# A change to a kernel

A Trainium2 kernel in raw Bass. Each change is traced through the code before it is run; then its result is given, and at the end why.

## The inputs

From the reference program:

~~~python
D_MODEL = 1024
BATCH = 1
SEQ = 256
DEPTH = 1
HEAD_DIM = 64
ROPE_DIM = HEAD_DIM // 4
ROPE_THETA = 500000.0
DIFF_HEADS = 4
DIFF_V_DIM = 2 * HEAD_DIM
NSA_HEADS = 8
NSA_KV_HEADS = 2
NSA_GROUP = NSA_HEADS // NSA_KV_HEADS
N_BRANCH = 3
CMP_BLOCK = 32
CMP_STRIDE = 16
CMP_HIDDEN = 4 * HEAD_DIM
SEL_BLOCK = 64
SEL_TOP_N = 16
WINDOW = 512
D_FF = 2816
Q_BLOCK = 128
SEL_Q_CHUNK = 64
MIX_WIDTH = DIFF_HEADS * DIFF_V_DIM + NSA_HEADS * HEAD_DIM
IN_SIZES = (DIFF_HEADS * 2 * HEAD_DIM, DIFF_HEADS * 2 * HEAD_DIM, DIFF_HEADS * DIFF_V_DIM,
            NSA_HEADS * HEAD_DIM) + (NSA_KV_HEADS * HEAD_DIM,) * 6 + (NSA_HEADS * N_BRANCH,)
IN_WIDTH = sum(IN_SIZES)
EPS = 1e-6
NEG_INF = -1e30
FORCE_SCORE = 1e9
DEPTH_2 = 2
ATTN_HEADS = 16
ATTN_KV_HEADS = 4
ATTN_GROUP = ATTN_HEADS // ATTN_KV_HEADS
ATTN_HEAD_DIM = 64
ATTN_Q_DIM = ATTN_HEADS * ATTN_HEAD_DIM
ATTN_KV_DIM = ATTN_KV_HEADS * ATTN_HEAD_DIM
ATTN_IN_DIM = ATTN_Q_DIM + 2 * ATTN_KV_DIM
WINDOW_2 = 128
def setup_inputs(seed=0):
    out = dict(first_inputs(seed))
    for name, value in second_inputs(seed + 1).items():
        if name != "x":
            out[name + "_2"] = value
    return out
def setup_inputs(seed=0):
    import zlib
    import numpy as np
    out = dict(_drawn_inputs(seed))
    spreads = {}
    factors = {'lambda_k1': 8.0,
     'lambda_q2': 8.0,
     'cmp_pe_k': 8.0,
     'attn_q_gain_2': 7.648,
     'attn_k_gain_2': 8.0,
     'gdn_norm_2': 3.486,
     'ffn_conv_b_2': 5.572,
     'attn_sinks_2': 8.0}
    for name, (base, spread) in spreads.items():
        noise = np.random.default_rng([zlib.crc32(name.encode()), seed]).standard_normal(out[name].shape)
        drawn = base * np.exp(spread * noise) if base else spread * noise
        out[name] = jnp.asarray(drawn.astype(out[name].dtype))
    for name, factor in factors.items():
        out[name] = (out[name] * factor).astype(out[name].dtype)
    return out
~~~

## The kernel

This version passes the check below. Parts that the changes do not touch are left out, as marked.

~~~python
from contextlib import ExitStack
import numpy as _np
import concourse.bass as bass
from concourse import mybir
SEQ, D = 256, 1024
ITEM = 2048
EPS = 1e-6
NEG = -1e30
MIX_Q_ORDER = [0, 4, 1, 5, 2, 6, 3, 7]
ATT_Q_ORDER = [8 * p + 4 * a + j for p in range(2) for j in range(4) for a in range(2)]
ATT_HEADS = [4 * g + h for g in range(4) for h in (0, 2, 1, 3)]
LEVELS = [32, 64]
PARAMS = {"gains": 56, "subln": 1, "gdn_norm": 1, "gdn_conv": 128, "ffn_conv": 144, "ffn_bias": 48, "a_log": 16,
          "dt_bias": 16, "pe": 32, "w2k": 256, "w2v": 128, "lambdas": 256, "qk_gain": 128, "sinks": 16, "small": 448}
CONSTS = {"ident": 128, "causal": 128, "before": 128, "upto": 128, "after": 128, "blocks": 128,
          "neg_eye": 32, "not_below": 32, "cmp_valid": 32, "own_head": 8, "spread": 128, "rope": 32, "inv_freq": 8,
          "ones": 128}
COUNTS = [("ff1", 33), ("mix_in", 15), ("mix_out", 4), ("ff2", 33), ("att_in", 6), ("att_out", 4),
          ("glu1", 36), ("gdn_qkv", 16), ("gdn_z", 8), ("gdn_out", 8), ("glu2", 36)]
FIRST, N_ITEMS = {}, 0
for _name, _n in COUNTS:
    FIRST[_name] = N_ITEMS
    N_ITEMS += _n
FFNS = {"ff1": (22, False, 0), "ff2": (22, False, 22), "glu1": (24, True, 44), "glu2": (24, True, 68)}
TURNS = ["ff1", "mix_out", "att_out", "gdn_out0", "gdn_out1"]
NORMS = ["ff1", "mix_in", "ff2", "att_in", "glu1", "gdn_qkv", "glu2"]
BEHIND = {"ff1": "mix_in", "ff2": "att_in"}
HALVED = ["mix_in", "ff2", "att_in", "glu1", "gdn_qkv", "glu2"]
SCALED_ROWS = ["ff1", "ff2", "glu1", "gdn_qkv", "glu2"]
WHOLE = [(0, 0), (0, 1), (1, 0), (1, 1)]
EARLY = [(0, 0), (1, 0), (0, 1), (1, 1)]
# ... lines 32 to 37 stand in the diff
Z_GATE_AT = [6, 9, 13, 20, 25]
Z_SPLIT_AT = [7, 11, 14, 22, 30]
MIX_ORDER = [9, 0, 1, 2, 3, 11, 12, 13, 14, 4, 5, 6, 7, 8, 10]
ATT_ORDER = [4, 0, 1, 2, 3, 5]
TURN_AT = [3, 4, 5, 6, 10, 11, 12]
def two_blocks(nc, ins, out):
    f32, f32r, bf16 = mybir.dt.float32, mybir.dt.float32r, mybir.dt.bfloat16
    ALU, ACT, AX = mybir.AluOpType, mybir.ActivationFunctionType, mybir.AxisListType
    ctx = ExitStack()
    with ctx:
        def sb(name, shape, dt=f32):
            return ctx.enter_context(nc.sbuf_tensor(name, shape, dt))
        def sem(name):
            return ctx.enter_context(nc.semaphore(name))
        raw = sb("raw", [128, 3, ITEM])
        w_hi = sb("w_hi", [128, 3, ITEM], f32r)
        w_lo = sb("w_lo", [128, 3, ITEM], f32r)
# ... lines 55 to 66 left out
        con = sb("con", [128, sum(CONSTS.values())])
# ... lines 68 to 80 left out
        def C(name):
            return columns(con, CONSTS, name)
# ... lines 83 to 87 left out
        ident = C("ident")
        gains = P("gains").rearrange("p (n k) -> p n k", k=8)
        bank = [ctx.enter_context(nc.psum_tensor(f"bank{i}", [128, 512], f32)) for i in range(8)]
        used = [0]
        def room(*shape):
            n = 1
            for s in shape:
                n *= s
            at = used[0]
            used[0] += n
            assert used[0] <= 15872, used[0]
            flat = arena[:, at:at + n]
            if len(shape) == 1:
                return flat
            names = "abcd"[:len(shape)]
            sizes = {c: s for c, s in zip(names[1:], shape[1:])}
            return flat.rearrange(f"p ({' '.join(names)}) -> p {' '.join(names)}", **sizes)
        used[0] = 0
# ... lines 106 to 111 stand in the diff
        expo = room(3, 512)
        expoT = room(2, 512)
        shared_at = used[0]
        rot = room(4, 224)
        used[0] = shared_at
        v_pad = room(2, 2, 320)
        blockT = expo[:, 0:2, :].rearrange("p a (g c) -> p a g c", g=2)
        hidden = room(4, 32)
        hidden2 = room(4, 32)
        kc_diag = room(2, 16)
        v_cmp = room(128)
        v_diag = room(8, 64)
        cmp_s = room(2, 8, 16)
        mixed = room(1024)
        c_expT = room(2, 128)
        c_sums = expoT
        c_mask = room(2, 16)
        used[0] = 0
        qkv = room(2, 4096)
        qkT = room(16, SEQ)
        g_work = room(5, 512)
# ... lines 133 to 135 left out
        g_spare = room(2, 512)
# ... lines 137 to 198 left out
        par_loaded, con_loaded = sem("par_loaded"), sem("con_loaded")
        post_gain_loaded, stored = sem("post_gain_loaded"), sem("stored")
        w_hi_done, w_lo_done, item_done = sem("w_hi_done"), sem("w_lo_done"), sem("item_done")
        dve_step, act_step, pool_step = sem("dve_step"), sem("act_step"), sem("pool_step")
        x_ready, x_half, y_half = sem("x_ready"), sem("x_half"), sem("y_half")
        squares_ready, variance_ready, rstd_ready = sem("squares_ready"), sem("variance_ready"), sem("rstd_ready")
        rows_ready, turned, turned_hi, turned_lo = sem("rows_ready"), sem("turned"), sem("turned_hi"), sem("turned_lo")
# ... lines 206 to 211 stand in the diff
        setup_hi, setup_done = sem("setup_hi"), sem("setup_done")
        copied = sem("copied")
        keys_zeroed, v_padded = sem("keys_zeroed"), sem("v_padded")
        heads_ready, heads_turned, heads_copied = sem("heads_ready"), sem("heads_turned"), sem("heads_copied")
        head_squares, head_sums, head_normed = sem("head_squares"), sem("head_sums"), sem("head_normed")
        small_product, small_copied = sem("small_product"), sem("small_copied")
# ... lines 218 to 249 left out
        HEADS = {"mix_in": [], "att_in": []}
# ... lines 251 to 262 left out
        UNITS = {name: [n for n, (t, h0, _) in enumerate(groups) if name == "att_in" or h0 >= 4]
# ... lines 264 to 288 left out
        def turn(name):
            return 4 * TURNS.index(name)
        def halves(name, t, k=0):
            return 8 * HALVED.index(name) + 4 * t + k // 2
        def scaled(name, t, h):
            return 4 * SCALED_ROWS.index(name) + 2 * t + h + 1
# ... lines 295 to 315 left out
        def _(sp):
            sp.dma_start(x[:, 0, :], ins["x"][0:128, :]).then_inc(x_loaded[0], 16)
            sp.dma_start(x[:, 1, :], ins["x"][128:256, :]).then_inc(x_loaded[1], 16)
            sp.dma_start(con[:, 0:128], ins["consts"][:, 0:128]).then_inc(con_loaded, 16)
# ... lines 320 to 323 left out
            sp.wait_ge(con_loaded, 16)
            sp.dma_start(con[:, 128:], ins["consts"][:, 128:]).then_inc(con_loaded, 16)
            with sp.Fori(1, N_ITEMS // 3) as r:
                for s in range(3):
                    sp.wait_ge(w_lo_done, 3 * r + s - 2)
                    item = ins["weights"][bass.ds(3 * r + s, 1), :, :]
                    sp.dma_start(raw[:, s, :], item.rearrange("a p n -> p (a n)")).then_inc(slot_loaded[s], 16)
            for i in range(N_ITEMS // 3 * 3, N_ITEMS):
                sp.wait_ge(w_lo_done, i - 2)
# ... lines 333 to 338 left out
        def _(pe):
            def exact(to, w, left, start, stop, moving_w=False):
                w_parts, l_parts = w, left
                pairs = [(w_parts[0], l_parts[0]), (w_parts[0], l_parts[1]), (w_parts[1], l_parts[0])]
                for n, (a, b) in enumerate(pairs):
                    lhsT, rhs = (b, a) if moving_w else (a, b)
                    last = nc.tensor.matmul(to, lhsT, rhs, start=start and n == 0, stop=stop and n == 2)
                return last
            def weights(i, a, b):
                return w_hi[:, i % 3, a:b], w_lo[:, i % 3, a:b]
            def left(k, a=0, b=SEQ):
# ... lines 350 to 359 stand in the diff
                    return nc.tensor.transpose(to, source[:, t, 128 * k:128 * k + 128], ident)
                for t in range(2):
                    for k in range(8):
                        if k % 4 == 0:
                            pe.wait_ge(rows_ready, scaled(name, t, k // 4))
                        last = turn(t, k)
                        if t == 1 and k % 2:
                            last.then_inc(turned, 1)
            def turn_half(name, t):
                if name in RAW_POWERS:
                    pe.wait_ge(x_ready, 2 * NORMS.index(name) + t - 1)
                for k in range(8):
                    if name not in RAW_POWERS and k % 4 == 0:
                        pe.wait_ge(rows_ready, scaled(name, t, k // 4))
                    if t == 1 and k == 4:
                        pe.wait_ge(half_lo, halves(name, 0, 2) + 1)
                    rows = x if name in RAW_POWERS else xn
# ... lines 377 to 382 stand in the diff
                    pe.wait_ge(o_normed, j // 2 + 1)
                else:
                    pe.wait_ge(o_last, 1)
                if j in (4, 5):
                    pe.wait_ge(turned_lo, turn("gdn_out0") + j - 1)
                if j == 3:
# ... lines 389 to 391 left out
                for k in range(2):
                    for t in range(2):
                        rows = slice(2048 + 128 * (2 * j + k), 2176 + 128 * (2 * j + k))
                        last = nc.tensor.transpose(turned_bank(name, at)[:, 256 * k + 128 * t:256 * k + 128 * t + 128],
                                                   qkv[:, t, rows], ident)
                last.then_inc(turned, 1)
# ... lines 398 to 410 stand in the diff
                    to = bank[4 + f % 4]
                    for part in range(2):
# ... lines 413 to 422 stand in the diff
                def down_rows(m, i, t):
                    for h in range(2):
                        for j in range(2):
                            f = 2 * m + j
                            last = exact(bank[2 * t + h][:, :], weights(i, 1024 * j + 512 * h, 1024 * j + 512 * h + 512),
                                         left(8 + f % 4, 128 * t, 128 * t + 128), f == 0, f == n_tiles - 1, True)
# ... lines 429 to 431 left out
                def down(m, i, q):
                    pe.wait_ge(w_lo_done, i + 1 + 6 * q)
# ... lines 434 to 440 left out
                    if name in BEHIND and final:
                        down_rows(m - 1, i - 1, 1).then_inc(item_done, 1)
                    down_rows(m, i, 1).then_inc(item_done, 1)
                ffn_order(pe, name, tile, down)
            def project_small(a, b):
                for kk in range(8):
                    last = exact(bank[7][0:b - a, 0:SEQ], (ws_hi[:, kk, a:b], ws_lo[:, kk, a:b]), left(kk),
                                 kk == 0, kk == 7)
                last.then_inc(small_product, 1)
            def turn_small(n, use):
                pe.wait_ge(small_copied, use + 1)
                for t in range(2):
                    last = nc.tensor.transpose(bank[7][:, 32 * t:32 * t + n], small_T[0:n, 128 * t:128 * t + 128],
                                               ident[0:n, 0:n])
                last.then_inc(gates_ready, 1)
            def project_out(name, behind, halves=1):
                parts = 2 * halves
                def part_rows(h, q, t):
                    i = FIRST[name] + parts * h + q
                    pe.wait_ge(w_lo_done, i + 1)
                    for n in range(4):
                        kk = 4 * q + n
                        if behind in TURNED_EARLY and (h, q, t, n) == (1, parts - 1, 1, 2):
                            turn_half(behind, 0)
                        if h == 0 and halves == 1 and t == 0 and kk % 2 == 0:
                            pe.wait_ge(turned_lo, turn(name) + kk // 2 + 1)
                        if h == 0 and halves == 1 and t == 1 and kk == 0:
                            pe.wait_ge(turned_lo, turn(name) + 3)
                        if h == 0 and halves == 2 and n == 0 and t == 0:
                            pe.wait_ge(turned_lo, turn("gdn_out0") + 2 * q + 2)
                        if q == 0 and halves == 2 and n == 0 and t == 0 and h == 0:
                            pe.wait_ge(r_read_scaled, 4)
                        if q == 0 and halves == 2 and n == 0 and t == 0 and h == 1:
                            pe.wait_ge(r_out_read, 8)
                        last = exact(bank[2 * t + h][:, :], weights(i, 512 * n, 512 * n + 512),
                                     left(kk, 128 * t, 128 * t + 128), kk == 0, kk == 8 * halves - 1, True)
                    return last
                for h in range(2):
                    for q in range(parts - 2 * h):
                        part_rows(h, q, 0)
                        part_rows(h, q, 1).then_inc(item_done, 1)
                        if h == 0 and halves == 2 and q < 2:
                            turn_gated(4 + 2 * q)
                            turn_gated(5 + 2 * q)
                part_rows(1, parts - 2, 0)
                part_rows(1, parts - 1, 0).then_inc(y_done, 1)
                part_rows(1, parts - 2, 1).then_inc(item_done, 1)
                part_rows(1, parts - 1, 1).then_inc(item_done, 1)
            def turn_heads(layer, b, to):
# ... lines 490 to 494 left out
                for j in range(2):
                    for t in range(2):
                        at = 128 * (2 * block + j)
                        last = nc.tensor.transpose(bank[to[b % len(to)]][:, 256 * j + 128 * t:256 * j + 128 * t + 128],
                                                   proj[:, t, at:at + 128], ident)
                last.then_inc(heads_turned, 1)
            def project_rows(i, n, t):
                for kk in range(8):
                    last = exact(bank[4 + n % 3][:, 256 * t:256 * t + 256],
                                 weights(i, 256 * kk, 256 * kk + 256), left(kk, 128 * t, 128 * t + 128),
                                 kk == 0, kk == 7, True)
                return last
            def project_block(i, n, count_before):
                pe.wait_ge(w_lo_done, i + 1)
# ... lines 509 to 511 left out
                last.then_inc(item_done, 1)
            def project_early(name, n, t):
                i = FIRST[name] + n
                pe.wait_ge(w_lo_done, i + 1)
                for kk in range(8):
                    if n == 0 and kk % 2 == 0:
                        pe.wait_ge(half_lo, halves(name, t, kk) + 1)
                    last = exact(bank[4 + n % 3][:, 256 * t:256 * t + 256],
                                 weights(i, 256 * kk, 256 * kk + 256), left(kk, 128 * t, 128 * t + 128),
                                 kk == 0, kk == 7, True)
                if t == 1:
                    last.then_inc(item_done, 1)
            def first_rows(name):
                turn_half(name, 0)
                project_early(name, 0, 0)
                project_early(name, 1, 0)
                turn_half(name, 1)
                project_early(name, 2, 0)
            def scores(layer, n):
# ... lines 531 to 538 left out
                for c in range(count):
                    q, k, half_of, _, _, _ = HEADS[layer][h0 + c]
# ... lines 541 to 545 left out
            def attention(layer):
                groups, base, units, u_base = GROUPS[layer], GROUPS_BEFORE[layer], UNITS[layer], UNITS_BEFORE[layer]
                def turn_expo(u):
# ... lines 549 to 552 left out
                    for b in range(4):
                        last = nc.tensor.transpose(bank[6][:, 128 * b:128 * b + 128],
                                                   expo[:, n % 3, 128 * b:128 * b + 128], ident)
                    last.then_inc(expo_turned, 1)
                def values(u):
                    t, h0, count = groups[units[u]]
                    pe.wait_ge(expoT_ready, u_base + u + 1)
                    if layer == "mix_in" and h0 < 8:
                        for c in range(count):
                            _, _, _, v, _, head = HEADS[layer][h0 + c]
# ... lines 563 to 572 left out
                    for c in range(0, count, 2):
                        _, _, _, v, b, head = HEADS[layer][h0 + c]
# ... lines 575 to 586 left out
                for n in range(len(groups)):
# ... lines 588 to 595 left out
                    if layer == "mix_in" and n == 14:
                        for t in range(2):
                            pe.wait_ge(diff_normed, t + 1)
                        for j in range(2):
                            for k in (2 * j, 2 * j + 1):
                                for t in range(2):
                                    at = 256 * (k % 2) + 128 * t
                                    last = nc.tensor.transpose(bank[j][:, at:at + 128],
                                                               xn[:, t, 128 * k:128 * k + 128], ident)
                            last.then_inc(diff_turned, 1)
                values(len(units) - 1)
            def mixer_projection():
                first_rows("mix_in")
                for p, b in enumerate(MIX_ORDER):
# ... lines 610 to 612 left out
                    elif p == 14:
                        pe.wait_ge(heads_copied, 7)
                        scores("mix_in", 0)
                        pe.wait_ge(w_lo_done, i + 1)
# ... lines 617 to 619 left out
                        project_rows(i, 10, 1).then_inc(item_done, 1)
                    elif b < 11:
                        project_block(i, projections(p), 0)
                    else:
                        kv, part = (b - 11) // 2, (b - 11) % 2
                        pe.wait_ge(w_lo_done, i + 1)
                        pe.wait_ge(c_blocks, kv + 1)
                        for k in range(8):
                            last = exact(bank[kv][0:30, 0:256], weights(i, 256 * k, 256 * k + 256),
                                         (c_block(hT_hi, kv)[:, 8 * part + k, 0:30],
                                          c_block(hT_lo, kv)[:, 8 * part + k, 0:30]),
                                         part == 0 and k == 0, part == 1 and k == 7, True)
                        last.then_inc(item_done, 1)
                    if p == 1:
                        project_small(0, 24)
                        pe.wait_ge(c_twice, 1)
                        for kv in range(2):
                            for g in range(2):
                                for t in range(2):
                                    at = 512 * t + 256 * kv + 128 * g
                                    last = nc.tensor.transpose(
                                        bank[kv][:, 256 * g + 128 * t:256 * g + 128 * t + 128],
                                        mixed[:, at:at + 128], ident)
# ... lines 643 to 647 left out
                    if p in TURN_AT:
                        turn_heads("mix_in", TURN_AT.index(p), [7])
                    if p == 9:
                        pe.wait_ge(c_rows, 2)
                        for kv in range(2):
                            for h in range(2):
                                at = 512 + 256 * kv + 128 * h
                                last = nc.tensor.transpose(bank[2][:, 64 * kv + 32 * h:64 * kv + 32 * h + 30],
                                                           mixed[0:30, at:at + 128], ident[0:30, 0:30])
# ... lines 657 to 672 left out
                    if p == 14:
                        for t in range(2):
                            pe.wait_ge(c_probs, t + 1)
                            last = nc.tensor.transpose(bank[2][:, 128 * t:128 * t + 128],
                                                       cmp_s[:, t].rearrange("p h c -> p (h c)"), ident)
# ... lines 678 to 698 left out
            def attention_projection():
# ... lines 700 to 707 left out
                pe.wait_ge(w_lo_done, i + 1)
# ... lines 709 to 711 left out
                project_rows(i, 5, 1).then_inc(item_done, 1)
# ... lines 713 to 722 left out
            def z_part(n):
                for c in range(z_chunks[0], z_chunks[0] + n):
                    i, t, kk = c // 16, c % 16 // 8, c % 8
                    if c % 16 == 0:
                        pe.wait_ge(w_lo_done, FIRST["gdn_z"] + i + 1)
# ... lines 728 to 731 left out
                    last = exact(bank[3 + 4 * (i % 2)][:, 256 * t:256 * t + 256],
                                 weights(FIRST["gdn_z"] + i, 256 * kk, 256 * kk + 256),
                                 left(kk, 128 * t, 128 * t + 128), kk == 0, kk == 7, True)
                    if c % 16 == 15:
                        last.then_inc(item_done, 1)
                z_chunks[0] += n
            def convolved():
                def rows(j):
# ... lines 740 to 742 left out
                    for t in range(2):
                        for n in range(2):
                            last = nc.tensor.transpose(bank[j % 3][:, 256 * t + 128 * n:256 * t + 128 * n + 128],
                                                       g_conv[j % 3][:, 256 * n + 128 * t:256 * n + 128 * t + 128],
                                                       ident)
                    last.then_inc(g_rows_turned, 1)
                def back(j):
# ... lines 750 to 752 left out
                    for n in range(2):
                        for t in range(2):
                            at = 128 * (2 * j + n)
                            last = nc.tensor.transpose(
                                bank[3 + 4 * (j % 2)][:, 256 * n + 128 * t:256 * n + 128 * t + 128],
                                qkv[:, t, at:at + 128], ident)
                    last.then_inc(g_qk_turned, 1)
                def block_args():
                    pe.wait_ge(g_qk_copied, 8)
                    pe.wait_ge(a_masks, 1)
                    for t in range(2):
# ... lines 764 to 767 left out
                        nc.tensor.matmul(to[:, :], ident, spread(decay_sum[:, t, :], 32), start=False, stop=True)\
# ... lines 769 to 775 left out
                                rows_of = qkT[:, 8 + k, at:at + 32]
                                last = nc.tensor.matmul(bank[5][32 * q:32 * q + 32, 256 * t + 32 * k:256 * t + 32 * k + 32],
                                                        rows_of, rows_of, start=True, stop=True)
                    last.then_inc(a_grams, 1)
                def channels(k):
                    pe.wait_ge(w_lo_done, FIRST["gdn_qkv"] + k + 1)
                    if k >= 3:
# ... lines 783 to 801 stand in the diff
                        pe.wait_ge(g_decay, 1)
                        for t in range(2):
                            nc.tensor.matmul(bank[7][:, 16 * t:16 * t + 16], C("upto"), decay[:, t, :],
                                             start=True, stop=True)
                        nc.tensor.matmul(bank[7][:, 32:48], C("ones"), decay[:, 0, :], start=True, stop=True)\
                            .then_inc(g_sums, 1)
                    if k >= 2:
# ... lines 809 to 985 left out
            pe.wait_ge(con_loaded, 16)
# ... lines 987 to 990 left out
            project_out("mix_out", "ff2")
            ffn("ff2")
            attention_projection()
            attention("att_in")
            project_out("att_out", "glu1")
            ffn("glu1")
# ... lines 997 to 1006 left out
            project_out("gdn_out", "glu2", 2)
            ffn("glu2")
        @block.scalar
        def _(act):
# ... lines 1011 to 1015 left out
            def split(i, r=0):
                if i >= N_ITEMS:
                    return
                act.wait_ge(slot_loaded[i % 3], 16 * (i // 3 + 1) + 16 * r)
                if i >= 3:
                    act.wait_ge(item_done, i - 2 + 3 * r)
                nc.scalar.activation(w_hi[:, i % 3, :], raw[:, i % 3, :], ACT.Copy).then_inc(w_hi_done, 1)
            def turn_out(name, scale, banks=range(4)):
                hi = hT_hi if name == "gdn_out1" else aT_hi
                for j in banks:
# ... lines 1026 to 1034 left out
                    for k in range(0, 2, step):
                        last = nc.scalar.activation(
                            hi[:, 2 * j + k:2 * j + k + step, :].rearrange("p a c -> p (a c)"),
                            source[:, 256 * k:256 * (k + step)], ACT.Copy, scale=scale(2 * j + k))
                    last.then_inc(turned_hi, 1)
            def norm_squares(name):
                n = NORMS.index(name)
# ... lines 1042 to 1048 left out
            def pre_norm(name):
                norm_squares(name)
                n = NORMS.index(name)
# ... lines 1052 to 1059 left out
            def ffn(name):
                n_tiles, conv, f0 = FFNS[name]
                if name not in HALVED:
                    pre_norm(name)
                def tile(f, i, q):
                    gate = bank[4 + f % 4][:, 0:256]
                    act.wait_ge(item_done, i + 1 + 6 * q)
                    tanh_of = gate
                    if conv:
                        tap = P("ffn_conv")[:, 72 * (name == "glu2"):72 * (name == "glu2") + 72]
                        bias = P("ffn_bias")[:, 24 * (name == "glu2"):24 * (name == "glu2") + 24]
# ... lines 1071 to 1081 left out
                    nc.scalar.activation(hT_hi[:, f % 4, :], f_hid[:, f % 2, :], ACT.Copy).then_inc(hid_hi, 1)
# ... lines 1083 to 1092 left out
            def results_done(name, t):
                if t == 0:
                    act.wait_ge(y_done, RESULTS.index(name) + 1)
                else:
                    act.wait_ge(item_done, FIRST[name] + dict(COUNTS)[name])
# ... lines 1098 to 1102 left out
            def turn_half(name, t, tiles=range(8)):
                n = NORMS.index(name)
                for k in tiles:
                    if k % 2 == 0:
                        act.wait_ge(half_turned, halves(name, t, k) + 1)
                    last = nc.scalar.activation(aT_hi[:, k, 128 * t:128 * t + 128], half_bank(t, k), ACT.Copy,
                                                scale=gains[:, n, k:k + 1])
                    if k % 2:
                        last.then_inc(half_hi, 1)
            def row_squares(name, t):
                act.wait_ge(x_ready, 2 * NORMS.index(name) + t - 1)
                nc.scalar.activation(xn[:, t, :], x[:, t, :], ACT.Square, accum_out=sumsq[:, t:t + 1])\
                    .then_inc(squares_ready, 1)
            def into_halves(result, name):
                post_squares(result, (0,))
                split(FIRST[name] + 1)
                turn_half(name, 0)
                post_squares(result, (1,))
                split(FIRST[name] + 2)
                turn_half(name, 1)
                row_squares(name, 0)
                row_squares(name, 1)
            def half_squares(name, t, h):
                if h == 0:
                    act.wait_ge(x_half, 2 * HALF_ADDED.index(name) + t + 1)
                else:
                    act.wait_ge(x_ready, 2 * NORMS.index(name) + t - 1)
# ... lines 1130 to 1132 left out
            def result_squares(name, t, h):
                if h == 0:
                    act.wait_ge(item_done, FIRST[name] + 2)
                else:
                    results_done(name, t)
                nc.scalar.activation(xn[:, t, 512 * h:512 * h + 512], bank[2 * t + h][:, :], ACT.Square,
                                     accum_out=sumsq[:, 2 * t + h:2 * t + h + 1]).then_inc(y_squares, 1)
            def normed_halves(result, name):
                result_squares(result, 0, 0)
                result_squares(result, 1, 0)
# ... lines 1143 to 1156 stand in the diff
                if name != "gdn_qkv":
                    split(FIRST[name] + 1)
                before = 2 if name == "gdn_qkv" else 8
                turn_half(name, 0, range(before))
# ... lines 1161 to 1166 stand in the diff
                act.wait_ge(rstd_ready, RAW_POWERS[layer])
                for t in range(2):
                    last = nc.scalar.activation(proj[:, t, 256 * block:256 * block + 256],
                                                bank[4 + n % 3][:, 256 * t:256 * t + 256], ACT.Copy,
                                                scale=row_rstd[:, t:t + 1])
                last.then_inc(copied, 1)
            def copy_heads(layer, b, banks):
# ... lines 1174 to 1180 left out
                else:
                    at = 2 * ATT_ORDER[b] if layer == "att_in" else 2 * b if b < 2 else 2 * b - 4
                    nc.scalar.activation(heads[:, at:at + 2, :], source, ACT.Copy, scale=scales[b])\
# ... lines 1184 to 1186 left out
                nc.scalar.activation(to[0][0:64], source[0:64], ACT.Copy, scale=scales[b])
                nc.scalar.activation(to[1][64:128], source[64:128], ACT.Copy, scale=scales[b])\
                    .then_inc(heads_copied, 1)
            def mixer_projection():
                for p, b in enumerate(MIX_ORDER):
# ... lines 1192 to 1198 left out
                    if p == 1:
                        for kv in range(2):
                            act.wait_ge(c_turned, kv + 1)
                            rows = bank[kv][:, :].rearrange("p (g c) -> p g c", g=2)
                            nc.scalar.activation(blockT[0:64, kv, :, :], rows[0:64, :, :], ACT.Copy)
                            nc.scalar.activation(blockT[64:128, kv, :, 0:255], rows[64:128, :, 1:256], ACT.Copy)\
# ... lines 1205 to 1212 left out
                    if p in TURN_AT:
                        copy_heads("mix_in", TURN_AT.index(p), [7])
# ... lines 1215 to 1265 left out
            def attention(layer):
                groups, base, units, u_base = GROUPS[layer], GROUPS_BEFORE[layer], UNITS[layer], UNITS_BEFORE[layer]
                exponentials(layer, 2)
                for n in range(len(groups)):
                    if n in units:
                        u = units.index(n)
# ... lines 1272 to 1274 left out
                        nc.scalar.activation(expoT[:, u % 2, :], bank[6][:, :], ACT.Copy)\
# ... lines 1276 to 1282 left out
            def convolved():
                taps = P("gdn_conv").rearrange("p (f t) -> p f t", t=4)
                for k in range(16):
                    act.wait_ge(item_done, FIRST["gdn_qkv"] + k + 1)
                    if k >= 3:
                        act.wait_ge(g_rows_turned, k - 2)
                    for n in range(2):
                        last = nc.scalar.activation(g_conv[k % 3][:, 256 * n:256 * n + 256],
                                                    bank[4 + k % 3][:, 256 * n:256 * n + 256], ACT.Copy,
                                                    scale=taps[:, 2 * k + n, 3:4])
                    last.then_inc(g_scaled, 1)
                    split(FIRST["gdn_qkv"] + k + 3)
# ... lines 1295 to 1318 left out
            def rows_out(j):
                act.wait_ge(g_rows_turned, j + 1)
                nc.scalar.activation(qkv[:, :, 256 * j:256 * j + 256],
                                     bank[j % 3][:, :].rearrange("p (t c) -> p t c", t=2), ACT.Copy, scale=0.5)\
# ... lines 1323 to 1329 left out
            def heads_back(j):
                act.wait_ge(g_qk_turned, j + 1)
                nc.scalar.activation(qkT[:, 2 * j:2 * j + 2, :],
                                     bank[3 + 4 * (j % 2)][:, :].rearrange("p (j c) -> p j c", j=2), ACT.Copy)\
# ... lines 1334 to 1340 left out
            def z_gate(i):
                act.wait_ge(item_done, FIRST["gdn_z"] + i + 1)
# ... lines 1343 to 1357 left out
            def prod_32(b, t):
                act.wait_ge(d_prod, 4 * b + t + 1)
                for a in (32, 96):
                    last = nc.scalar.activation(prod[t][0][a:a + 32, 0:128], bank[4 * t][a:a + 32, 0:128], ACT.Copy)
                last.then_inc(d_prod_copied, 1)
            def prod_64(b, t):
                act.wait_ge(d_prod, 4 * b + 2 + t + 1)
                nc.scalar.activation(prod[t][1][64:128, 0:256], bank[4 * t][64:128, 0:256], ACT.Copy)\
                    .then_inc(d_prod_copied, 1)
            def new_out(b, t):
# ... lines 1368 to 1370 left out
                nc.scalar.activation(recurrent(b)[0][t], bank[2 + 4 * t][:, :], ACT.Copy).then_inc(r_new_copied, 1)
            def state_out(b):
# ... lines 1373 to 1375 left out
                nc.scalar.activation(recurrent(b)[1], bank[3][:, :], ACT.Copy).then_inc(r_state_copied, 1)
# ... lines 1377 to 1405 left out
            def set_up():
                act.wait_ge(par_loaded, 32)
                nc.scalar.activation(ws_hi[:, :, :], P("small").rearrange("p (k c) -> p k c", c=56), ACT.Copy)\
# ... lines 1409 to 1422 left out
            normed_halves("mix_out", "ff2")
            ffn("ff2")
            into_halves("ff2", "att_in")
# ... lines 1426 to 1430 left out
            plain_halves("glu1")
            ffn("glu1")
            plain_halves("gdn_qkv")
# ... lines 1434 to 1451 left out
            plain_halves("glu2")
            ffn("glu2")
        @block.gpsimd
        def _(pool):
# ... lines 1456 to 1544 left out
            nc.gpsimd.tensor_copy(masks[:, 1, :].rearrange("p (h c) -> p h c", h=4), spread(C("after"), 4, 1))
# ... lines 1546 to 1577 left out
        def _(dve):
# ... lines 1579 to 1583 left out
            def split(i, r=0):
                if i >= N_ITEMS:
                    return
                dve.wait_ge(w_hi_done, i + 1 + 3 * r)
                nc.vector.tensor_tensor(w_lo[:, i % 3, :], raw[:, i % 3, :], w_hi[:, i % 3, :].bitcast(f32),
                                        ALU.subtract).then_inc(w_lo_done, 1)
# ... lines 1590 to 1594 left out
            def turn_out(name, scale, banks=range(4)):
                n = TURNS.index(name)
                hi, lo = (hT_hi, hT_lo) if name == "gdn_out1" else (aT_hi, aT_lo)
                for j in banks:
# ... lines 1599 to 1607 left out
                    last.then_inc(turned_lo, 1)
            def pre_norm(name):
                n = NORMS.index(name)
# ... lines 1611 to 1655 left out
            def row_mean(name, t):
                before, order = ROW_SQUARES[name]
                dve.wait_ge(squares_ready, before + order.index((t, 0)) + 1)
                mean(t, 1.0 / D)
            def row_variance(name, t):
                before, order = ROW_SQUARES[name]
                dve.wait_ge(squares_ready, before + order.index((t, 1)) + 1)
# ... lines 1663 to 1669 left out
            def normed_halves(name):
# ... lines 1671 to 1674 left out
                def add(t, h):
                    dve.wait_ge(y_scaled, 2 + EARLY.index((t, h)) + 1)
# ... lines 1677 to 1686 left out
                root = variance(0, 1.0 / D)
                weigh(0, 1)
                dve.wait_ge(rstd_ready, root)
                add(0, 0)
                add(0, 1)
                row_mean(name, 0)
                scale_rows(0, row_variance(name, 0))
# ... lines 1694 to 1703 stand in the diff
                scale_rows(1, root)
                turn_half(name, 0, range(6, 8))
                turn_half(name, 1)
                split(FIRST[name] + 1)
                split(FIRST[name] + 2)
            def add_result(name, t, h):
                if h == 0 and name in FFNS:
                    dve.wait_ge(y_half, 2 * (name == "glu2") + t + 1)
                elif h == 0:
                    dve.wait_ge(item_done, FIRST[name] + dict(COUNTS)[name] // 2)
                elif t == 0:
                    dve.wait_ge(y_done, RESULTS.index(name) + 1)
                else:
                    dve.wait_ge(item_done, FIRST[name] + dict(COUNTS)[name])
# ... lines 1718 to 1720 left out
            def plain_halves(result, name):
                if result in FFNS:
# ... lines 1723 to 1730 left out
                    turn_half(name, 0, range(2))
                    root = row_variance(name, 1)
                    turn_half(name, 0, range(2, 4))
                    scale_rows(1, root)
                    turn_half(name, 0, range(4, 8))
                else:
# ... lines 1737 to 1743 left out
                    turn_half(name, 0, range(4))
                    add_result(result, 1, 1)
                    turn_half(name, 0, range(4, 6))
                    root = row_variance(name, 1)
                    turn_half(name, 0, range(6, 8))
                    scale_rows(1, root)
                turn_half(name, 1)
                split(FIRST[name] + 1)
                split(FIRST[name] + 2)
            def turn_half(name, t, tiles=range(8)):
                n = NORMS.index(name)
                for k in tiles:
                    if k % 2 == 0:
                        dve.wait_ge(half_hi, halves(name, t, k) + 1)
                    rows = slice(128 * t, 128 * t + 128)
                    last = nc.vector.scalar_tensor_tensor(aT_lo[:, k, rows], half_bank(t, k), gains[:, n, k:k + 1],
                                                          aT_hi[:, k, rows].bitcast(f32), ALU.mult, ALU.subtract)
                    if k % 2:
                        last.then_inc(half_lo, 1)
            def into_halves(name, norm, factor):
                n = NORMS.index(name)
                add_normed(norm, factor, 0)
                split(FIRST[name] + 1)
                turn_half(name, 0)
                add_normed(norm, factor, 1)
                split(FIRST[name] + 2)
                turn_half(name, 1)
# ... lines 1771 to 1777 left out
            def ffn(name):
                n_tiles, conv, f0 = FFNS[name]
                if name not in HALVED:
                    pre_norm(name)
                tap = P("ffn_conv")[:, 72 * (name == "glu2"):72 * (name == "glu2") + 72]
# ... lines 1783 to 1808 left out
                def down(m, i, q):
                    if m < n_tiles // 2 - 1 - (name in BEHIND or name == "glu1"):
                        split(i + 3, 2 * q)
                ffn_order(dve, name, tile, down)
            def rope(b, cos, sin):
# ... lines 1814 to 1816 left out
                parts = [rot[:, a, at:at + 64].rearrange("p (t h d) -> p t h d", t=2, d=8) for a in range(4)]
                cos, sin = spread(cos, 4, 2), spread(sin, 4, 2)
                for to, a, c in zip(parts, (x1, x2, x2, x1), (cos, sin, cos, sin)):
                    last = nc.vector.tensor_tensor(to, a, c, ALU.mult)
                link(last)
                nc.vector.tensor_tensor(x1, parts[0], parts[1], ALU.subtract)
                nc.vector.tensor_tensor(x2, parts[2], parts[3], ALU.add).then_inc(heads_ready, 1)
            def mixer_projection():
                table = C("rope").rearrange("p (f t c) -> p f t c", f=2, t=2)
                for p, b in enumerate(MIX_ORDER):
# ... lines 1827 to 1862 left out
                    if p in (6, 8):
                        kv = (p - 6) // 2
                        dve.wait_ge(item_done, FIRST["mix_in"] + p + 1)
# ... lines 1866 to 1904 left out
            def split_half(i, h):
# ... lines 1906 to 1908 left out
                last = nc.vector.tensor_tensor(w_lo[:, i % 3, c], raw[:, i % 3, c], w_hi[:, i % 3, c].bitcast(f32),
                                               ALU.subtract)
                if h == 1:
                    last.then_inc(w_lo_done, 1)
# ... lines 1913 to 1976 left out
            def compressed_blocks():
                pe_terms = P("pe").rearrange("p (v l) -> p v l", v=2)
                for kv in range(2):
                    dve.wait_ge(c_copied, kv + 1)
                    sums = c_sums[:, kv, :].rearrange("p (l c) -> p l c", c=32)
                    for g in range(2):
                        view = blockT[:, kv, g, :].rearrange("p (c l) -> p l c", l=16)[:, 0:16:2, :]
                        for part in range(2):
                            term = spread(pe_terms[:, kv, 8 * part:8 * part + 8], 15)
                            last = nc.vector.tensor_tensor(sums[:, 8 * part:8 * part + 8, 15 * g:15 * g + 15],
                                                           view[:, :, part:part + 15], term, ALU.add)
# ... lines 1988 to 2024 left out
            def convolved():
                taps = P("gdn_conv").rearrange("p (f t) -> p f t", t=4)
                for k in range(16):
# ... lines 2028 to 2038 left out
                    split(FIRST["gdn_qkv"] + k + 3)
# ... lines 2040 to 2060 left out
            def solve_blocks():
# ... lines 2062 to 2072 left out
                for j in range(1, 31):
# ... lines 2074 to 2078 left out
                    if j in Z_GATE_AT:
                        z_gate(Z_GATE_AT.index(j))
                    if j == 30:
                        z_gate(5)
                    if j in Z_SPLIT_AT:
                        split(FIRST["gdn_z"] + 3 + Z_SPLIT_AT.index(j))
# ... lines 2085 to 2223 left out
            def set_up():
# ... lines 2225 to 2227 left out
                dve.wait_ge(con_loaded, 32)
                link(nc.vector.memset(masks[:, :, :], 0.0))
                nc.vector.tensor_copy(ident_b[:, :], ident)
# ... lines 2231 to 2234 left out
                        nc.vector.tensor_copy(rows[:, :, 0, :], spread(C("before"), 2, 1))
# ... lines 2236 to 2251 left out
                for part in (6.28125, 0.0019350051879882812, 3.019916e-07):
                    link(nc.vector.scalar_tensor_tensor(rest, trig[:, 3, :], -part, rest, ALU.mult, ALU.add))
# ... lines 2254 to 2263 left out
            dve.wait_ge(con_loaded, 16)
# ... lines 2265 to 2273 left out
            normed_halves("ff2")
            ffn("ff2")
# ... lines 2276 to 2282 left out
            plain_halves("att_out", "glu1")
            ffn("glu1")
            plain_halves("glu1", "gdn_qkv")
# ... lines 2286 to 2303 left out
            plain_halves("gdn_out", "glu2")
            ffn("glu2")
            for t, h in WHOLE:
                add_result("glu2", t, h)
# ... lines 2308 to 2384 left out
def _constants():
# ... lines 2386 to 2392 left out
    c = {
        "ident": f(i == j),
# ... lines 2395 to 2431 left out
~~~

## The check

Each version is built for the chip and then run in the instruction-level simulator with its race detector on. The run must end, and the outputs must be finite and agree with the reference within bounds. A version can fail by a data race, a semaphore race, a deadlock, NaN or inf, wrong values, a read of memory that it has not written, or a refusal by the build. The simulator fills memory that was never written with NaN and refuses most reads of bytes that still belong to an earlier tile.

## Change 1, to the kernel above

~~~diff
--- before.py
+++ after.py
@@ -32,6 +32,7 @@
 ROW_SQUARES = {"ff2": (4, WHOLE), "glu1": (10, EARLY), "gdn_qkv": (14, WHOLE), "glu2": (18, EARLY)}
 SQUARES_BEFORE = {"ff1": 0, "mix_in": 2, "att_in": 8}
 TURNED_EARLY = {"glu1": "att_out", "glu2": "gdn_out"}
+FLIPPED = ["ff2", "glu1", "gdn_qkv", "glu2"]
 HALF_ADDED = ["ff2", "glu1", "gdn_qkv", "glu2"]
 RAW_POWERS = {"mix_in": 6, "att_in": 16}
 RESULTS = ["ff1", "mix_out", "ff2", "att_out", "glu1", "gdn_out", "glu2"]
@@ -106,6 +107,8 @@
         f_gate = room(2, SEQ)
         f_tanh = room(2, SEQ)
         f_hid = room(2, SEQ)
+        used[0] = 15360
+        flip = room(512)
         used[0] = 0
         proj = room(2, 2816)
         heads = room(12, SEQ)
@@ -206,6 +209,7 @@
         gate_scaled, gate_conv, gate_tanh = sem("gate_scaled"), sem("gate_conv"), sem("gate_tanh")
         hid_ready, hid_hi, hid_lo = sem("hid_ready"), sem("hid_hi"), sem("hid_lo")
         y_done = sem("y_done")
+        flipped, flip_copied = sem("flipped"), sem("flip_copied")
         y_scaled, gate_rows = sem("y_scaled"), sem("gate_rows")
         half_turned, half_hi, half_lo = sem("half_turned"), sem("half_hi"), sem("half_lo")
         y_squares, conv_step, silu_step = sem("y_squares"), sem("conv_step"), sem("silu_step")
@@ -350,10 +354,6 @@
                 if k >= 8:
                     return hT_hi[:, k - 8, a:b], hT_lo[:, k - 8, a:b]
                 return aT_hi[:, k, a:b], aT_lo[:, k, a:b]
-            def keep_clock(to, n):
-                pe.wait_ge(con_loaded, 32)
-                for _ in range(n):
-                    nc.tensor.matmul(to[:, :], ident, con[:, 0:512], start=True, stop=True)
             def turn_rows(name, source):
                 def turn(t, k):
                     to = turned_bank(name, k // 2)[:, 256 * (k % 2) + 128 * t:256 * (k % 2) + 128 * t + 128]
@@ -377,6 +377,33 @@
                     last = nc.tensor.transpose(half_bank(t, k), rows[:, t, 128 * k:128 * k + 128], ident)
                     if k % 2:
                         last.then_inc(half_turned, 1)
+            def flipped_rows(name, t):
+                i = FIRST[name]
+                pe.wait_ge(w_lo_done, i + 1)
+                parts = [w[:, i % 3, :] for w in (w_hi, w_lo)]
+                if name == "gdn_qkv":
+                    parts = [w.rearrange("p (k g c) -> p k g c", k=8, g=2) for w in parts]
+                else:
+                    parts = [w.rearrange("p (g k c) -> p k g c", g=2, k=8) for w in parts]
+                to = bank[4][:, 256 * t:256 * t + 256].rearrange("p (g c) -> p g c", g=2)
+                for k in range(8):
+                    if k % 2 == 0:
+                        pe.wait_ge(half_lo, halves(name, t, k) + 1)
+                    last = exact(to, [w[:, k] for w in parts], left(k, 128 * t, 128 * t + 128), k == 0, k == 7, True)
+                last.then_inc(flipped, 1)
+            def flip_back(name):
+                pe.wait_ge(flip_copied, 2 * FLIPPED.index(name) + 2)
+                for g in range(2):
+                    for t in range(2):
+                        last = nc.tensor.transpose(bank[4][:, 256 * g + 128 * t:256 * g + 128 * t + 128],
+                                                   flip[:, 256 * t + 128 * g:256 * t + 128 * g + 128], ident)
+                last.then_inc(item_done, 1)
+            def halves_flipped(name):
+                if name not in TURNED_EARLY:
+                    turn_half(name, 0)
+                flipped_rows(name, 0)
+                turn_half(name, 1)
+                flipped_rows(name, 1)
             def turn_gated(j):
                 name, at = ("gdn_out0", j) if j < 4 else ("gdn_out1", j - 4)
                 if j < 6:
@@ -398,13 +425,12 @@
             def ffn(name):
                 n_tiles, conv, f0 = FFNS[name]
                 if name in HALVED:
-                    if name not in TURNED_EARLY:
-                        turn_half(name, 0)
-                    keep_clock(bank[4], 4 if name == "ff2" else 2)
-                    turn_half(name, 1)
+                    halves_flipped(name)
                 else:
                     turn_rows(name, xn)
                 def tile(f, i, q):
+                    if f == 0 and name in HALVED:
+                        return
                     pe.wait_ge(w_lo_done, i + 1 + 6 * q)
                     if f0 + f >= 4:
                         pe.wait_ge(hid_ready, f0 + f - 3 + 4 * q)
@@ -413,10 +439,9 @@
                         for k in range(8):
                             at = 1024 * part + 128 * k
                             if f == 0 and part == 0 and k % 2 == 0:
-                                if name in HALVED:
-                                    pe.wait_ge(half_lo, halves(name, 1, k) + 1)
-                                else:
-                                    pe.wait_ge(turned_lo, turn(name) + k // 2 + 1)
+                                pe.wait_ge(turned_lo, turn(name) + k // 2 + 1)
+                            if f == 1 and part == 1 and k == 0 and name in HALVED:
+                                flip_back(name)
                             last = exact(to[:, 256 * part:256 * part + 256], weights(i, at, at + 128), left(k),
                                          k == 0, k == 7)
                     last.then_inc(item_done, 1)
@@ -783,19 +808,17 @@
                         pe.wait_ge(g_conv_ready, k - 2)
                     for n in range(2):
                         for kk in range(8):
-                            if k == 0 and n == 0 and kk % 2 == 0:
-                                pe.wait_ge(half_lo, halves("gdn_qkv", 1, kk) + 1)
                             at = 256 * kk + 128 * n
                             last = exact(bank[4 + k % 3][:, 256 * n:256 * n + 256],
                                          weights(FIRST["gdn_qkv"] + k, at, at + 128), left(kk), kk == 0, kk == 7)
                     last.then_inc(item_done, 1)
-                turn_half("gdn_qkv", 0)
-                keep_clock(bank[4], 1)
-                turn_half("gdn_qkv", 1)
+                halves_flipped("gdn_qkv")
                 for k in range(16):
-                    channels(k)
                     if k == 0:
                         project_small(24, 56)
+                        flip_back("gdn_qkv")
+                    else:
+                        channels(k)
                     if k == 1:
                         turn_small(32, 1)
                     if k == 3:
@@ -1143,14 +1166,20 @@
                 result_squares(result, 0, 1)
                 half_squares(name, 0, 0)
                 half_squares(name, 0, 1)
+                split(FIRST[name] + 1)
                 result_squares(result, 1, 1)
                 turn_half(name, 0, range(6))
                 half_squares(name, 1, 0)
                 half_squares(name, 1, 1)
                 turn_half(name, 0, range(6, 8))
                 turn_half(name, 1)
-                split(FIRST[name] + 1)
+                copy_flipped(name)
                 split(FIRST[name] + 2)
+            def copy_flipped(name):
+                for t in range(2):
+                    act.wait_ge(flipped, 2 * FLIPPED.index(name) + t + 1)
+                    nc.scalar.activation(flip[:, 256 * t:256 * t + 256], bank[4][:, 256 * t:256 * t + 256], ACT.Copy)\
+                        .then_inc(flip_copied, 1)
             def plain_halves(name):
                 for t, h in ROW_SQUARES[name][1][:3]:
                     half_squares(name, t, h)
@@ -1161,6 +1190,9 @@
                 half_squares(name, 1, 1)
                 turn_half(name, 0, range(before, 8))
                 turn_half(name, 1)
+                if name == "gdn_qkv":
+                    split(FIRST[name] + 1)
+                copy_flipped(name)
                 split(FIRST[name] + 2)
             def copy_block(layer, i, n, block):
                 act.wait_ge(item_done, i + 1)
@@ -1694,10 +1726,11 @@
                 dve.wait_ge(y_squares, 8)
                 root = variance(1, 1.0 / D)
                 weigh(1, 1)
+                turn_half(name, 0, range(2))
                 dve.wait_ge(rstd_ready, root)
                 add(1, 0)
                 add(1, 1)
-                turn_half(name, 0, range(4))
+                turn_half(name, 0, range(2, 4))
                 row_mean(name, 1)
                 root = row_variance(name, 1)
                 turn_half(name, 0, range(4, 6))
~~~

### Trace

1. The diff, hunk by hunk.
 - `FLIPPED` gives four layers indices 0 to 3.
 - `flip = room(512)` sits at arena columns 15360 to 15871.
 - `flipped` and `flip_copied` are new semaphores.
 - `keep_clock` (writes to bank 4) goes.
 - PE gains `flipped_rows`, `flip_back` and `halves_flipped`, all on bank 4. `ffn` skips tile 0 for HALVED names and calls `flip_back` inside tile 1.
 - `convolved` on PE replaces `channels(0)` by `flip_back("gdn_qkv")` after `project_small`.
 - ACT `normed_halves` moves `split(FIRST[name] + 1)` up and adds `copy_flipped`.
 - ACT `plain_halves` adds `split(FIRST[name] + 1)` for `gdn_qkv`, then `copy_flipped`.
 - DVE `normed_halves` moves `turn_half(name, 0, range(2))` up.

2. Layout. An ffn item is read in the old tile at `1024 * part + 128 * k`, so `(g k c)` with g=2, k=8, c=128 is the same 2048 columns. For `gdn_qkv`, `256 * kk + 128 * n` is `(k g c)`. With `moving_w=True`, `lhsT` is `left(...)` [128, 128] and `rhs` is [128, 2, 128]. The output is 128 tokens by 256 features, 256 fp32 columns in one bank. `flip_back` moves `flip[256t+128g]` to `bank[4][256g+128t]`, which is part g, token half t: the old tile layout. This closes.

3. Bank 4 lifetime. Does `flipped_rows(name, 0)` overwrite live data? The removed `keep_clock(bank[4], ...)` wrote the whole bank at that place or earlier, with only `con_loaded` as its wait. The new writes add waits on `w_lo_done` and `half_lo`, so they are no earlier. The second half's `start` clears bits over the whole bank (the Trainium skill's page on PSUM), but the t=0 group is already complete. `flip_back` waits `flip_copied >= 2 * index + 2`: 2, 4, 6, 8. ACT posts two per layer in the same order.

4. Can ACT read columns 0:256 of bank 4 while PE writes 256:512? The first copy of `copy_flipped` waits `flipped` for t=0 only, and it stands after ACT's `turn_half(name, 1)`. PE starts `flipped_rows(name, 1)` as `half_lo` climbs. The bytes are disjoint, but the bank and quadrants are shared, and the PSUM page calls such overlap a collision. The half-turns also release a reader every second tile while PE goes on writing; the `half_bank` definition is left out. This is a possible hazard on silicon and stays open.

5. Waits of the removed tile 0. It waited for every `half_lo` of t=1. `flipped_rows(name, 1)` waits `halves(name, 1, k) + 1` for k=0, 2, 4, 6, the last being 8·idx+8. So tile 1 may use bank 5 and all of aT. `f == 0` already marks the first product (`down_rows` uses it for `start`), and tile 1 precedes `down` of m=0, so neither is inside a repeated loop body.

6. Deadlock for ff2. PE waits `half_lo` for t=0, four pairs. DVE gives pair 0 after `weigh(1, 1)`, and needs `half_hi` from ACT's `turn_half(name, 0, range(6))`. ACT reaches that after `result_squares(result, 1, 1)`, which needs only the end of mix_out. The moved `split(FIRST + 1)` needs `item_done >= FIRST - 1`, the third mix_out item, which PE posts without these. Pairs 2 and 3 need `half_squares(name, 1, ...)`, which need `add(1, ...)`, which stand before them on DVE. `scale_rows(1, root)` precedes `turn_half(name, 0, range(6, 8))`. No cycle appears. Tile 1 waits item FIRST+1, split by both engines without tile 0's `item_done`. Closed.

7. Item counts. `flip_back` posts `item_done` for item FIRST in the middle of tile 1, before tile 1's own post. The order FIRST, FIRST+1 holds. In `convolved`, k=0 posts it through `flip_back`, before `channels(1)`.

8. ACT splits for `gdn_qkv`. Is item FIRST+1 converted exactly once? `split` ends with `.then_inc(w_hi_done, 1)`, and DVE waits `w_hi_done >= i + 1`, so one increment per item is required. The unchanged part of `plain_halves` reads `if name != "gdn_qkv": split(FIRST[name] + 1)`, and the old body ended `turn_half(name, 1)` then `split(FIRST[name] + 2)`. Every old line of that function is printed. The passing kernel therefore converts `gdn_qkv` item FIRST+1 outside it; with no conversion at all `w_hi_done` would stay one short and DVE's later splits would never finish.

9. Where that is. DVE's `down` skips one split for `name in BEHIND or name == "glu1"`, and DVE's `plain_halves` then does `split(FIRST[name] + 1)` for every layer. ACT has the opposite exemption, so the natural place is ACT's `down` near the end of `ffn("glu1")`. ACT's `down` is left out, but the count argument does not need it: the diff removes no other split on ACT for this item.

10. Effect. FIRST["gdn_qkv"] is 33+15+4+33+6+4+36 = 131. Item 132 uses slot 0. The old split takes `w_hi_done` to 133. After ACT's `turn_half("gdn_qkv", 1)` the new line writes `w_hi[:, 0, :]` again and takes the count to 134. Its waits, `slot_loaded[0]` at 16·45 and `item_done >= 130`, are already met. Meanwhile DVE, after its own `turn_half(name, 1)`, runs `split(132)` with `w_hi_done >= 133`, which the first conversion satisfies. It reads `w_hi[:, 0, :]` with nothing ordering it against the second ACT write.

11. It goes on. DVE `split(133)` waits `w_hi_done >= 134`, which the duplicate satisfies. ACT converts item 133 only after `copy_flipped`, so DVE can read slot 1 of `w_hi` before or during that write. Every later split is likewise one count early. The extra count comes from ACT in its own program order, so the first symptom is overlapping accesses to `w_hi`. Same bytes on two engines are a hazard without a semaphore, as the Trainium skill's architecture overview says.

12. Other places. `flip` at 15360 may overlay part of `g_spare`; lines 133 to 135 and the users are left out, so no verdict rests on it. ACT's `activation` of 256 columns into SBUF from PSUM fp32 is legal.

13. Weighing. The layout, the counts of `flipped` and the wait chains close. The bank 4 overlap is possible but uncertain. The second conversion of item 132 by ACT is unordered with DVE's read of the same slot and shifts all later handshakes. The forecast is a data race on `w_hi` at the `gdn_qkv` hand-over.

Verdict before the run: it fails with a data race (chance of passing: 17 in 100).

### Result

The version failed with a data race.

~~~text
PsumBankConflict: PSUM bank conflict (core 0): PE WRITE(bank4) and the earlier Activation READ(bank4) both use PSUM bank 4, partitions 0-31, and nothing orders them: the earlier instruction is Activation instruction #269 and engine PE is only synchronized with Activation instructions through #262.
Prior Instruction I-7682 : ACT Activation wait:S[flipped]>=1 out=[dt.float32@arena_set+15360:[[15872, 128], [1, 256]]] in=[dt.float32@bank4_set:[[512, 128], [1, 256]], 0, 1, 0] func=ActivationFunctionType.Copy  update:S[flip_copied]++1
Current Instruction I-1994 :  PE Matmult wait:S[half_lo]>=13 out=[dt.float32@bank4_set+256:[[512, 128], [1, 256]]] in=[dt.float32r@w_hi_set+2048:[[6144, 128], [1024, 2], [1, 128]], dt.float32r@aT_hi_set+128:[[2048, 128], [1, 128]]] start_tensor_calc=True stop_tensor_calc=False tile_size=(128, 128) tile_position=(0, 0) 
~~~

## Trying a fix

Trace step 4 left this open. Activation #269 reads bank4 columns 0:256 into arena 15360, while PE's product with S[half_lo]>=13 (ff2, t=1, k=0) writes bank4+256. PE must wait for the first `flip_copied`. Steps 8 to 11 also find item 132 converted twice, so that added split goes.

~~~diff
--- before.py
+++ after.py
@@ -404,4 +404,5 @@
                 flipped_rows(name, 0)
                 turn_half(name, 1)
+                pe.wait_ge(flip_copied, 2 * FLIPPED.index(name) + 1)
                 flipped_rows(name, 1)
             def turn_gated(j):
@@ -1191,6 +1192,4 @@
                 turn_half(name, 0, range(before, 8))
                 turn_half(name, 1)
-                if name == "gdn_qkv":
-                    split(FIRST[name] + 1)
                 copy_flipped(name)
                 split(FIRST[name] + 2)
~~~

PE's second half now starts only after ACT's copy of the first. That copy needs only the first product and the half turns, all earlier on PE, so no cycle arises. The thresholds 1, 3, 5, 7 match two copies per layer. Removing the duplicate split restores one `w_hi_done` per item. The main risk left is `flip` at 15360, which may share columns with `g_spare`, in an order that no printed line settles. Chance of passing: 72 in 100.

The patched version passed the check.

The run confirms that PE's wait for the first `flip_copied` and the removal of the added split together satisfy the check; the patched version was not run on a chip. The wait cures the bank 4 fault, and neither hunk was tested alone. PE gives up running its second product beside ACT's first copy, and also beside the end of ACT's `turn_half(name, 1)`, which stands before that copy. ACT could instead have waited for the second `flipped` before both copies. The `flip` and `g_spare` remark was a guess at left-out lines.

## Why change 1 failed

The deciding rule is the one on the Trainium skill's PSUM page: two engines in one bank and quadrant at the same time raise `PSUM_COLLISION`, disjoint columns included. A chip is therefore harmed whenever the two overlap in time, with an error and wrong reads. Before the change, tile 0 filled both parts of bank 4 before its one `item_done`, for which ACT waited, and `keep_clock` had no reader.

For the split, each item may add one to `w_hi_done`, since DVE takes the count as the item's number.

The trace in hindsight. The forecast of failure by a data race held, but through a wrong leading cause: step 13 named `w_hi`, while the message names bank 4 in `ff2`, met before `gdn_qkv`. Step 4 had the real pair, then left it as "a possible hazard".

Step 13 weighs the pair too lightly in "The bank 4 overlap is possible but uncertain": the printed waits leave the pair unordered in every layer of `FLIPPED`; only whether the two meet in time is open.

Step 9 guessed at ACT's left-out `down`. The count argument of steps 8 and 10 recomputes: `FIRST["gdn_qkv"]` is 131, item 132 takes `w_hi_done` to 133, the duplicate to 134. The patched version drops that second `split(FIRST[name] + 1)`, which fits it, but no run shows its failure. Step 12's doubt about `g_spare` has no trace in the passing run, which settles nothing about a chip.

To carry over. When a change lets one engine read the first half of a PSUM bank while another still fills the second half, check order per bank and quadrant rather than per column. Demand a wait that holds either the read until the last write or the next write until the read is done.
